# A change to a kernel

A Trainium2 kernel in raw Bass. Each change is traced through the code before it is run; then its result is given, and at the end why.

## The inputs

From the reference program:

~~~python
D_MODEL = 1024
BATCH = 1
SEQ = 128
DEPTH = 2
DEC_BATCH = 1
DEC_SEQ = 256
PAST_LEN = 128
GRID_W = 64
N_HEADS = 8
QK_NOPE = 64
QK_ROPE = 32
QK_DIM = QK_NOPE + QK_ROPE
V_DIM = 64
Q_LORA = 384
KV_LORA = 256
ROPE_THETA = 10000.0
Q_BLOCK = 128
LRU_WIDTH = 1024
LRU_BLOCKS = 8
LRU_BW = LRU_WIDTH // LRU_BLOCKS
CONV_W = 4
LRU_C = 8.0
FF_HIDDEN = -(-8 * D_MODEL // (3 * 256)) * 256
N_MOD = 6
EPS = 1e-6
OFF_KV = Q_LORA
OFF_KR = OFF_KV + KV_LORA
OFF_LX = OFF_KR + QK_ROPE
OFF_LG = OFF_LX + LRU_WIDTH
OFF_MG = OFF_LG + LRU_WIDTH
IN_COLS = OFF_MG + 2 * D_MODEL
kernel_name = "hybrid_mla_rglru_diffusion_step"
~~~

The reference program's inputs, by name, type and shape:

~~~text
x_prompt: float32 [1, 128, 1024]
x_sample: float32 [1, 256, 1024]
cache_ckv: float32 [1, 2, 128, 256]
cache_krope: float32 [1, 2, 128, 32]
state_lru_fwd: float32 [1, 2, 1024]
state_lru_bwd: float32 [1, 2, 1024]
c: float32 [1, 1024]
c_ctx: float32 [1024]
w_mod: float32 [2, 1024, 6144]
b_mod: float32 [2, 6144]
g_pre_mix: float32 [2, 1024]
g_post_mix: float32 [2, 1024]
g_pre_ffn: float32 [2, 1024]
g_post_ffn: float32 [2, 1024]
w_in: float32 [2, 1024, 4768]
g_q: float32 [2, 384]
w_q_up: float32 [2, 384, 768]
g_kv: float32 [2, 256]
w_kv_up: float32 [2, 256, 1024]
w_o_mla: float32 [2, 512, 1024]
conv_w: float32 [2, 4, 1024]
conv_b: float32 [2, 1024]
w_rg: float32 [2, 2, 8, 128, 128]
b_rg: float32 [2, 2, 1024]
w_ig: float32 [2, 2, 8, 128, 128]
b_ig: float32 [2, 2, 1024]
lru_lambda: float32 [2, 2, 1024]
w_o_lru: float32 [2, 1024, 1024]
w_out: float32 [2, 1024, 1024]
w_ffn_in: float32 [2, 1024, 5632]
w_ffn_out: float32 [2, 2816, 1024]
~~~

## The kernel

This version passes the check below. Parts that the changes do not touch are left out, as marked.

~~~python
from contextlib import ExitStack
import numpy as np
import concourse.bass as bass
from concourse import mybir
P = 128
D = 1024
DEPTH = 2
PAST = 128
HEADS = 8
NOPE, ROPE, VD = 64, 32, 64
QK = NOPE + ROPE
QL, KVL = 384, 256
LRU = 1024
FF = 2816
NMOD = 6
GRID_W = 64
EPS = 1e-6
TP, TS = 128, 256
T = TP + TS
TK = T + PAST
C = D // P
FC = FF // P
QC, KC = QL // P, KVL // P
OFF_KV = QL
OFF_KR = OFF_KV + KVL
OFF_LX = OFF_KR + ROPE
OFF_LG = OFF_LX + LRU
OFF_MG = OFF_LG + LRU
SCALE = float(QK) ** -0.5
TINY = 1e-30
F = mybir.dt.float32
FR = mybir.dt.float32r
ALU = mybir.AluOpType
ACT = mybir.ActivationFunctionType
AX = mybir.AxisListType
EXP_LN = "natural_log_exp_and_others"
GROUPS = ((0, slice(0, TP)), (1, slice(TP, T)))
ROWS_A = {}
ROWS_B = {}
# ... lines 40 to 46 left out
        _at += _k
NA = sum(k for _, k in ROWS_A.values())
NB = sum(k for _, k in ROWS_B.values())
MODS = ((4, "lx0", "lx1"), (5, "gg0", "kr"), (6, "qk", "m2a"), (7, "m2b", "m1a"), (8, "m1b", "ol0"), (9, "ol1", "om0"),
        (10, "fi0", "fi1"), (11, "fi2", "fi3"), (0, "fi4", "fi5"), (1, "fi6", "fi7"), (2, "fi8", "fi9"), (3, "fi10", "fo0"))
HOSTED = {host: r for r, host, _ in MODS}
FOLDED = {fold: r for r, _, fold in MODS}
NEXT = range(4)
class Load:
    def __init__(self, job, kc, cols, split, parts):
        self.job, self.kc, self.cols, self.split, self.parts = job, kc, cols, split, parts
def plan_loads():
    loads = []
    def mod(r, quarters):
        for i in quarters:
            loads.append(Load(("mod", r), 2, 512, False, [("rows", "w_mod", 2 * i, 2, r * 512, 512, 0)]))
    def w(job, name, c0, cols=512, chunks=(2, 2, 2, 2), second=None):
        k0 = 0
        for i, kc in enumerate(chunks):
            parts = [("rows", name, k0, kc, c0, cols, 0)]
            if second is not None:
                parts = [("rows", name, k0, kc, c0, cols // 2, 0), ("rows", name, k0, kc, second, cols // 2, cols // 2)]
            loads.append(Load(job, kc, cols, True, parts))
            if job in HOSTED and i in (0, 3):
                mod(HOSTED[job], (0, 1) if i == 0 else (2, 3))
            k0 += kc
    def gates(b):
        for name in ("w_rg", "w_ig"):
            loads.append(Load(f"gates{b}", 2, 512, True, [("gate", name, d, 4 * b, d * 512) for d in range(2)]))
# ... lines 76 to 101 left out
LOADS = plan_loads()
RAW = 3
SPL = 5
MODR = 2
SPLIT = [n for n, x in enumerate(LOADS) if x.split]
MODL = [n for n, x in enumerate(LOADS) if not x.split]
SIDX = {n: i for i, n in enumerate(SPLIT)}
MIDX = {n: i for i, n in enumerate(MODL)}
assert len(SPLIT) % RAW == 0 and len(SPLIT) % SPL == 0 and len(MODL) % MODR == 0, (len(LOADS), len(SPLIT))
def of_job(job):
    return [n for n, x in enumerate(LOADS) if x.job == job]
def pieces(load, dst, src):
    size = load.kc * load.cols
    if load.job[:2] not in ("qn", "kv"):
        return [(dst[:, 0:size], src[:, 0:size])]
    first, head = NOPE, QK if load.job[:2] == "qn" else NOPE + VD
    h = load.cols // head
    d = dst[:, 0:size].rearrange("p (k n) -> p k n", n=load.cols)
    s = src[:, 0:size].rearrange("p (k h e) -> p k h e", k=load.kc, h=h)
    return [(d[:, :, 0:h * first].rearrange("p k (h e) -> p k h e", h=h), s[:, :, :, 0:first]),
            (d[:, :, h * first:].rearrange("p k (h e) -> p k h e", h=h), s[:, :, :, first:])]
class Steps:
    def __init__(self, sem, labels, total):
        self.sem, self.known, self.total = sem, labels, total
        self.count, self.labels = 0, {}
    def step(self, *label, by=1):
        self.count += by
        if label:
            assert label not in self.labels, label
            self.labels[label] = self.count
        return self.sem, by
    def value(self, *label):
        return self.known[label] if self.known else 1
    def also(self, *label):
        self.labels[label] = self.count
def program(nc, A, plan):
    new_plan = {}
    with ExitStack() as ctx:
        def sb(name, shape, dt=F):
            return ctx.enter_context(nc.sbuf_tensor(name, shape, dt))
        def sem(name):
            return ctx.enter_context(nc.semaphore(name))
        def steps(name):
            labels, total = plan.get(name, ({}, 1))
            s = Steps(sem(name), labels, total)
            new_plan[name] = s
            return s
# ... lines 149 to 153 left out
        hh = sb("act_high", [P, C, T], FR)
        hl = sb("act_low", [P, C, T], FR)
        REGION = 2 * FC * T * 4
        arena_at = -(-nc.sbuf_base // 32) * 32
        sb("arena", [P, REGION // 4])
        ybuf = sb("ybuf", [P, C, T])
# ... lines 160 to 178 left out
        partial = sb("mod_partial", [P, 512])
# ... lines 180 to 184 left out
        sq = [sb(f"sq{i}", [P, T]) for i in range(4)]
        t = [sb(f"t{i}", [P, T]) for i in range(2)]
        rstd = sb("rstd", [P, T])
        negmax = sb("negmax", [P, 2])
        psums = sb("psums", [P, 2])
        prec = sb("prec", [P, 2])
        def region(name, at, shape, dt=F):
            return nc.alloc_sbuf_tensor_at(name, shape, dt, offset=arena_at + at)
        TB = T * 4
# ... lines 194 to 203 left out
        m2 = region("merge_lru", 12 * TB, [P, C, T])
# ... lines 205 to 209 left out
        oh = region("o_high", 0, [P, 4, T], FR)
        ol = region("o_low", 4 * TB, [P, 4, T], FR)
        kt = region("k_nope", 28 * TB, [P, 4, TK])
        kr = region("k_rope", 28 * TB + 4 * TK * 4, [P, TK])
# ... lines 214 to 219 left out
        ps = [ctx.enter_context(nc.psum_tensor(f"bank{i}", [P, 512], F)) for i in range(8)]
# ... lines 221 to 229 left out
        PE, AC, VE, GP = tensor_done, scalar_done, vector_done, gpsimd_done
# ... lines 231 to 240 left out
        def in_layer(l):
            def at(s, *label, prev=False):
                return s.sem, l * s.total + s.value(*label) + (0 if prev else s.total)
            return at
        def last(l, s):
            return s.sem, l * s.total + s.count + s.total
        def par_col(name, i):
            rows, off = (ROWS_A, 0) if name in ROWS_A else (ROWS_B, NA)
            return par[:, off + rows[name][0] + i:off + rows[name][0] + i + 1]
        def par_cols(name):
            rows, off = (ROWS_A, 0) if name in ROWS_A else (ROWS_B, NA)
            return par[:, off + rows[name][0]:off + rows[name][0] + rows[name][1]]
        jobs = [("par", [(VE, "par", 1)]), ("st_pre1", [(AC, "rs", "pre1")]),
                ("lx0", [(VE, "conv", 3)]), ("lx1", [(VE, "conv", 7)])]
# ... lines 255 to 257 left out
        jobs += [("qk", [(AC, "qkv", 3)]), ("kr", [(AC, "qkv", 5)]), ("m2a", [(AC, "m2", 3)]),
                 ("st_qkv", [(AC, "rs", "kv")]), ("m2b", [(AC, "m2", 7)]), ("krot", [(VE, "krot")]),
                 ("m1a", [(AC, "m1", 3)]), ("cache", [(VE, "cache")]), ("m1b", [(AC, "m1", 7)]),
                 ("outs", [(AC, "outs")]),
                 ("qn0", [(AC, "qn", 2)]), ("qn1", [(AC, "qn", 5)]), ("kn", [(AC, "kn", 3)]), ("vv", [(AC, "vv", 3)]),
                 ("qrot", [(VE, "qrot")]),
                 ("ol0", [(VE, "mix_lru", 3)]), ("ol1", [(VE, "mix_lru", 7)]),
                 ("attnA", [(AC, "pt", 23)]), ("attnB", [(VE, "o_low", 3)]),
                 ("om0", [(VE, "mix", 3)]), ("om1", [(VE, "mix", 7)]),
                 ("wo0", [(AC, "ysq", "post1", 3)]), ("wo1", [(AC, "ysq", "post1", 7)]), ("st_post1", [(AC, "rs", "post1")]),
                 ("st_pre2", [(AC, "rs", "pre2")])]
# ... lines 269 to 275 left out
                reads.append((VE, "mod", FOLDED[name]))
        names = [n for n, _ in jobs]
        if len(jobs) % 2:
            jobs.insert(names.index("attnA"), ("none", []))
            names = [n for n, _ in jobs]
        set_of = {n: i % 2 for i, (n, _) in enumerate(jobs)}
        def bank(job, b):
            return ps[4 * set_of[job] + b]
        def reads_before(job):
            i = names.index(job)
            k = i - 2
            while not jobs[k][1]:
                k -= 2
            return [(r, k < 0) for r in jobs[k][1]]
        block = ctx.enter_context(nc.Block())
        @block.sync
        def _(sp):
# ... lines 293 to 303 left out
            with sp.Fori(0, DEPTH) as l:
                at = in_layer(l)
                def vector_rows():
                    sp.wait_ge(*at(PE, "par", 1, prev=True))
                    sp.sem_inc(sync_passed, 1)
                    sp.wait_ge(start_pe, 2)
# ... lines 310 to 320 left out
                def cache_rows():
                    sp.wait_ge(*at(PE, "cache", prev=True))
                    sp.sem_inc(sync_passed, 1)
                    sp.dma_start(cache_c[:, :], A["cache_ckv"][0:1, bass.ds(l, 1), :, :].rearrange("b a t d -> (b a t) d")
                                 ).then_inc(*cache_full.step(by=16))
                    for q in range(4):
                        sp.dma_start(cache_k[:, q, :], A["cache_krope"][0:1, bass.ds(l, 1), :, :].rearrange(
                            "b a t d -> (b a t) d")).then_inc(*cache_full.step(by=16))
                    cache_full.also("all")
                def stores():
                    sp.wait_ge(*at(AC, "outs"))
                    sp.sem_inc(sync_passed, 1)
                    sp.dma_start(A["new_ckv"][0:1, bass.ds(l, 1), :, :].rearrange("b a t d -> (b a t) d"), out_c[:, :]
                                 ).then_inc(*stored.step(by=16))
                    sp.dma_start(A["new_krope"][0:1, bass.ds(l, 1), :, :].rearrange("b a t d -> (b a t) d"), out_k[:, :]
                                 ).then_inc(*stored.step(by=16))
                    for d, name in enumerate(("new_lru_fwd", "new_lru_bwd")):
                        sp.dma_start(A[name][0:1, bass.ds(l, 1), :].rearrange("b a (n p) -> (b a n) p", p=P),
                                     out_h[C * d:C * d + C, :]).then_inc(*stored.step(by=16))
                    stored.also("all")
# ... lines 341 to 397 left out
        def _(pe):
            def prologue():
# ... lines 400 to 402 left out
                for c in range(C):
                    if c == 7:
                        pe.wait_ge(start_ac, 1)
                    for a in range(3):
                        ins = nc.tensor.transpose(ps[c][:, a * P:a * P + P], tok[:, a, c * P:c * P + P], ident[:, :])
                    ins.then_inc(start_pe, 1)
                pe.wait_ge(start_mod, 16 * len(NEXT))
                pe.wait_ge(start_ve, C)
                for k in range(C):
                    for r in NEXT:
                        q = (k + r) % 4
                        ins = nc.tensor.matmul(ps[r][32 * q:32 * q + 32, :], cs[:, k, :], first_mod[:, r, k, :], start=k < 4,
                                               stop=k >= 4, skip_group_check=True)
                ins.then_inc(start_pe, 1)
                for r in NEXT:
                    pe.wait_ge(start_ve, C + 1 + r)
                    for g in range(4):
                        ins = nc.tensor.matmul(ps[4][:, 8 * r + 2 * g:8 * r + 2 * g + 2],
                                               tok_flat[:, 512 * r + P * g:512 * r + P * g + P], fold[:, :],
                                               start=r == 0 and g == 0, stop=True, skip_group_check=True)
                ins.then_inc(start_pe, 1)
            tok_flat = ybuf[:, :, :].rearrange("p c t -> p (c t)")
            prologue()
# ... lines 426 to 429 left out
            with pe.Fori(0, DEPTH) as l:
                at = in_layer(l)
                def banks_free(job):
                    for (s, *label), prev in reads_before(job):
                        pe.wait_ge(*at(s, *label, prev=prev))
                def split_job(job, high, low, ready=None, groups=None, after=None):
                    banks_free(job)
                    loads = of_job(job)
                    k = 0
                    total = sum(LOADS[n].kc for n in loads)
                    for i, n in enumerate(loads):
                        load = LOADS[n]
                        s = SIDX[n] % SPL
                        pe.wait_ge(*at(GP, "low", n))
                        view = [w[:, 0:load.kc * load.cols].rearrange("p (k n) -> p k n", n=load.cols) for w in (wh[s], wl[s])]
                        for kk in range(load.kc):
                            if ready is not None:
                                pe.wait_ge(*at(*ready, k))
                            gs = groups or [slice(g * P, g * P + P) for g in range(load.cols // P)]
                            for g, cols in enumerate(gs):
                                o = bank(job, g)[:, 0:T]
                                nc.tensor.matmul(o, view[0][:, kk, cols], high[:, k, :], start=k == 0, stop=False)
                                nc.tensor.matmul(o, view[0][:, kk, cols], low[:, k, :], start=False, stop=False)
                                ins = nc.tensor.matmul(o, view[1][:, kk, cols], high[:, k, :], start=False,
                                                       stop=k == total - 1)
                                if k == total - 1:
                                    ins.then_inc(*PE.step(job, g))
                                elif kk == load.kc - 1 and g == len(gs) - 1:
                                    ins.then_inc(*PE.step())
                            k += 1
                        PE.also("used", n)
                        if job in HOSTED and i in (0, 2):
                            mod_products(HOSTED[job], job, (0, 1) if i == 0 else (2, 3))
                        if job in FOLDED and i == len(loads) - 2:
                            mod_fold(FOLDED[job], job)
                        if after is not None and i in after:
                            after[i]()
                def mod_products(r, job, quarters):
                    for i in quarters:
                        n = of_job(("mod", r))[i]
                        pe.wait_ge(*at(mod_full[MIDX[n] % MODR], "load", n))
                        for kk in range(2):
                            k = 2 * i + kk
                            for b in range(4):
                                q = (k + b) % 4
                                ins = nc.tensor.matmul(bank(job, b)[32 * q:32 * q + 32, T:512], cs[:, k, :],
                                                       modw[MIDX[n] % MODR][:, 512 * kk + P * b:512 * kk + P * b + P],
                                                       start=False, stop=k >= 4, skip_group_check=True)
                        ins.then_inc(*PE.step("used", n))
                def mod_fold(r, job):
                    pe.wait_ge(*at(VE, "partial", r))
                    for g in range(4):
                        ins = nc.tensor.matmul(bank(job, 0)[:, T + 2 * g:T + 2 * g + 2], partial[:, P * g:P * g + P], fold[:, :],
                                               start=False, stop=True, skip_group_check=True)
                    ins.then_inc(*PE.step("fold", r))
                def stat(job, b, c, count, sqlabel):
                    pe.wait_ge(*at(AC, *sqlabel, c))
                    return nc.tensor.matmul(bank(job, b)[:, 0:T], ones[:, :], sq[c % 4][:, :], start=c == 0, stop=c == count - 1)
# ... lines 488 to 492 left out
                for c in range(C):
                    stat("st_pre1", 0, c, C, ("sq", "pre1")).then_inc(*PE.step("st", "pre1", c))
                split_job("lx0", hh, hl, ready=(VE, "h", "pre1"))
                split_job("lx1", hh, hl)
# ... lines 497 to 551 left out
                for j in range(2):
# ... lines 553 to 555 left out
                    for k in range(QC):
# ... lines 557 to 560 left out
                        for g in range(3):
# ... lines 562 to 566 left out
                            if k == QC - 1:
                                ins.then_inc(*PE.step("qn", 3 * j + g))
                            elif k == 1 and g == 2:
                                ins.then_inc(*PE.step("used", n))
                    PE.also("used", n)
                loads = of_job("kv")
                banks_free("kn")
                pe.wait_ge(*at(VE, "ckv_cache"))
                for k, n in enumerate(loads):
                    s = SIDX[n] % SPL
                    pe.wait_ge(*at(GP, "low", n))
                    pe.wait_ge(*at(VE, "ckv", k))
                    for g in range(4):
# ... lines 580 to 584 left out
                        if k == KC - 1:
                            ins.then_inc(*PE.step("kn", g))
                banks_free("vv")
                for g in range(4):
                    for k, n in enumerate(loads):
# ... lines 590 to 595 left out
                        ins = nc.tensor.matmul(o, ch[:, k, tk], wvl, start=False, stop=k == KC - 1)
                    ins.then_inc(*PE.step("vv", g))
                for n in loads:
                    PE.also("used", n)
                banks_free("qrot")
                for j in range(2):
                    pe.wait_ge(*at(AC, "qn", 3 * j + 2))
                    nc.tensor.matmul(bank("qrot", j)[:, 0:TS], rot[:, :], qr[:, j, TP:T], start=True, stop=True
                                     ).then_inc(*PE.step("qrot", j))
                split_job("ol0", hh, hl, ready=(VE, "lru_low"))
                split_job("ol1", hh, hl)
                banks_free("attnA")
                banks_free("attnB")
                pe.wait_ge(*at(VE, "qrot"))
                pe.wait_ge(*at(AC, "vv", 3))
                def scores(s):
                    h, q = divmod(s, 3)
                    if s >= 2:
                        pe.wait_ge(*at(AC, "exp", s - 2))
                    keys = slice(0, TP) if q == 0 else slice(TP, TK)
                    qs = slice(q * P, q * P + P)
                    o = bank("attnA", s % 2)[:, 0:keys.stop - keys.start]
                    half, quad = slice(64 * (h % 2), 64 * (h % 2) + 64), slice(32 * (h % 4), 32 * (h % 4) + 32)
                    nc.tensor.matmul(o, qt[half, h // 2, qs], kt[half, h // 2, keys], start=True, stop=False)
                    nc.tensor.matmul(o, qr[quad, h // 4, qs], kr[quad, keys], start=False, stop=True
                                     ).then_inc(*PE.step("scores", s))
                def turn(s):
                    n = 1 if s % 3 == 0 else 3
                    if s >= 2:
                        pe.wait_ge(*at(AC, "pt", s - 2))
                    pe.wait_ge(*at(VE, "probs", s))
                    for k in range(n):
                        ins = nc.tensor.transpose(bank("attnA", 2 + s % 2)[:, k * P:k * P + P],
                                                  sq[s % 2][:, k * P:k * P + P], ident[:, :])
                    ins.then_inc(*PE.step("turn", s))
                def values(s):
                    h, q = divmod(s, 3)
                    tiles = (0,) if q == 0 else (1, 2, 3)
                    if h % 2 == 0 and h >= 4 and q == 0:
                        pe.wait_ge(*at(VE, "o_low", h // 2 - 2))
                    pe.wait_ge(*at(AC, "pt", s))
                    half = slice(64 * (h % 2), 64 * (h % 2) + 64)
                    o = bank("attnB", (h // 2) % 2)[half, q * P:q * P + P]
                    for j, k in enumerate(tiles):
                        ins = nc.tensor.matmul(o, vv[:, k, h * VD:h * VD + VD], sq[2 + s % 2][:, j * P:j * P + P],
                                               start=j == 0, stop=j == len(tiles) - 1)
                    ins.then_inc(*PE.step("values", s))
                scores(0)
                for s in range(24):
                    if s + 1 < 24:
                        scores(s + 1)
                    turn(s)
                    if s >= 1:
                        values(s - 1)
                values(23)
                split_job("om0", oh, ol, ready=(VE, "o_low"))
                split_job("om1", oh, ol)
                split_job("wo0", hh, hl, ready=(VE, "mix_low"))
                def ysquares(which, chunks):
                    for c in chunks:
                        if c == 0:
                            banks_free(f"st_{which}")
                        stat(f"st_{which}", 0, c, C, ("ysq", which)).then_inc(*PE.step("st", which, c))
# ... lines 659 to 661 left out
                for c in range(C):
                    stat("st_pre2", 0, c, C, ("sq", "pre2")).then_inc(*PE.step("st", "pre2", c))
                for j in range(FC // 2):
                    split_job(f"fi{j}", hh, hl, ready=(VE, "h", "pre2") if j == 0 else None)
                split_job("fo0", hidh, hidl, ready=(VE, "hid_low"))
                split_job("fo1", hidh, hidl, after={2: lambda: ysquares("post2", range(4))})
                ysquares("post2", range(4, C))
            pe.wait_ge(VE.sem, DEPTH * VE.total + VE.value("x", "post2", C - 1))
            for a in range(3):
                for c in range(C):
                    ins = nc.tensor.transpose(ps[2 * a + c // 4][:, (c % 4) * P:(c % 4) * P + P], x[:, c, a * P:a * P + P],
                                              ident[:, :])
                    if c % 4 == 3:
                        ins.then_inc(end_pe, 1)
        @block.scalar
        def _(ac):
# ... lines 678 to 684 left out
            with ac.Fori(0, DEPTH) as l:
                at = in_layer(l)
                made = [0]
                def highs(job, ahead=2):
                    upto = SIDX[of_job(job)[-1]] + ahead
                    while made[0] <= min(upto, len(SPLIT) - 1):
                        m = made[0]
                        n = SPLIT[m]
                        ac.wait_ge(*at(raw_full[m % RAW], "load", n))
                        ac.wait_ge(*at(PE, "used", SPLIT[m - SPL], prev=m < SPL))
                        for high, w in pieces(LOADS[n], wh[m % SPL], raw[m % RAW]):
                            nc.scalar.activation(high, w, ACT.Copy).then_inc(*AC.step())
                        AC.also("high", n)
                        made[0] += 1
                def squares(which, of, label, prev=False):
                    for c in range(C):
                        ac.wait_ge(*at(VE, *label, c, prev=prev))
                        if c >= 4:
                            ac.wait_ge(*at(PE, "st", which, c - 4))
                        nc.scalar.activation(sq[c % 4][:, :], of[:, c, :], ACT.Square).then_inc(*AC.step("sq", which, c))
                def inverse_root(which, src, n):
                    nc.scalar.activation(rstd[:, :], src[:, 0:T], ACT.Ln, scale=1.0 / n, bias=epsc[:, 0:1]
                                         ).then_inc(*AC.step("rs", which))
                    ac.wait_ge(*last(l, AC))
                    nc.scalar.activation(rstd[:, :], rstd[:, :], ACT.Exp, scale=-0.5).then_inc(*AC.step("rstd", which))
                def make_high(dst, src, label, *out):
                    ac.wait_ge(*label)
                    nc.scalar.activation(dst, src, ACT.Copy).then_inc(*AC.step(*out))
# ... lines 713 to 759 left out
                    def root(e):
                        d, j = e
                        ac.wait_ge(*at(VE, "lnroot", 4 * b + j, d))
                        nc.scalar.activation(tau[:, d, j, :], tau[:, d, j, :], ACT.Exp, scale=0.5, bias=epsc[:, 2:3]
                                             ).then_inc(*AC.step("root", 4 * b + j, d))
# ... lines 765 to 799 left out
                def merge(job, dst, c0, label):
                    highs(job)
                    for b in range(4):
                        ac.wait_ge(*at(PE, job, b))
                        nc.scalar.activation(dst[:, c0 + b, :], bank(job, b)[:, 0:T], ACT.Sigmoid
                                             ).then_inc(*AC.step(label, c0 + b))
# ... lines 806 to 819 left out
                for k in range(KC):
                    nc.scalar.activation(ch[:, k, T:TK], bank("cache", 0)[:, k * P:k * P + P], ACT.Copy).then_inc(*AC.step())
                AC.also("cache_high")
                merge("m1b", m1, 4, "m1")
                for c in range(C):
                    make_high(hh[:, c, :], t[c % 2][:, :], at(VE, "lru_full", c), "lru_high", c)
                ac.wait_ge(*at(PE, "outs"))
                nc.scalar.activation(out_c[:, :], bank("outs", 0)[:, 0:KVL], ACT.Copy).then_inc(*AC.step())
                nc.scalar.activation(out_k[:, :], bank("outs", 1)[:, P - ROPE:P], ACT.Copy).then_inc(*AC.step())
                nc.scalar.activation(out_h[:, :], bank("outs", 2)[0:2 * C, 0:P], ACT.Copy).then_inc(*AC.step("outs"))
                highs("qn1")
                ac.wait_ge(*at(VE, "ckv", KC - 1))
# ... lines 832 to 837 left out
                for g in range(4):
                    ac.wait_ge(*at(PE, "kn", g))
                    nc.scalar.activation(kt[:, g, :], bank("kn", g)[:, :], ACT.Copy).then_inc(*AC.step("kn", g))
                highs("kv")
                for g in range(4):
                    ac.wait_ge(*at(PE, "vv", g))
                    nc.scalar.activation(vv[:, g, :], bank("vv", g)[:, :], ACT.Copy).then_inc(*AC.step("vv", g))
                highs("ol1")
                def turned(s):
                    n = 1 if s % 3 == 0 else 3
                    ac.wait_ge(*at(PE, "turn", s))
                    if s >= 2:
                        ac.wait_ge(*at(PE, "values", s - 2))
                    nc.scalar.activation(sq[2 + s % 2][:, 0:n * P], bank("attnA", 2 + s % 2)[:, 0:n * P], ACT.Copy
                                         ).then_inc(*AC.step("pt", s))
                def out_high(g):
                    ac.wait_ge(*at(PE, "values", 6 * g + 5))
                    nc.scalar.activation(oh[:, g, :], bank("attnB", g % 2)[:, 0:T], ACT.Copy).then_inc(*AC.step("o_high", g))
                for s in range(24):
                    n = TP if s % 3 == 0 else TK - TP
                    ac.wait_ge(*at(VE, "max", s))
                    if s >= 2:
                        ac.wait_ge(*at(PE, "turn", s - 2))
                        ac.wait_ge(*at(VE, "probs", s - 2))
                    nc.scalar.activation(sq[s % 2][:, 0:n], bank("attnA", s % 2)[:, 0:n], ACT.Exp, bias=negmax[:, s % 2:s % 2 + 1],
                                         accum_out=psums[:, s % 2:s % 2 + 1]).then_inc(*AC.step("exp", s))
                    if s >= 1:
                        turned(s - 1)
                    if s >= 8 and (s - 8) % 6 == 0:
                        out_high((s - 8) // 6)
                turned(23)
                out_high(3)
                highs("om1")
                for c in range(C):
                    make_high(hh[:, c, :], ybuf[:, c, :], at(VE, "mix", c), "mix_high", c)
                def y_out(jobs2, which):
                    for c in range(C):
# ... lines 875 to 877 left out
                        ac.wait_ge(*at(PE, job, c % 4))
                        nc.scalar.activation(ybuf[:, c, :], bank(job, c % 4)[:, 0:T], ACT.Copy).then_inc(*AC.step("y", which, c))
                        if c >= 4:
                            ac.wait_ge(*at(PE, "st", which, c - 4))
# ... lines 882 to 892 left out
                for j in range(FC // 2):
                    highs(f"fi{j}")
                    for g in range(2):
                        c = 2 * j + g
                        ac.wait_ge(*at(PE, f"fi{j}", g))
                        if c >= 4:
                            ac.wait_ge(*at(VE, "hid", c - 4))
                        nc.scalar.activation(sq[c % 4][:, :], bank(f"fi{j}", g)[:, 0:T], ACT.Silu).then_inc(*AC.step("silu", c))
                    for g in range(2):
                        c = 2 * j + g
# ... lines 903 to 908 left out
        def _(ve):
# ... lines 910 to 923 left out
            with ve.Fori(0, DEPTH) as l:
                at = in_layer(l)
                def own():
                    ve.wait_ge(*last(l, VE))
# ... lines 928 to 930 left out
                def scalar_reads(job):
                    for s, *label in jobs_reads[job]:
                        if s is AC:
                            ve.wait_ge(*at(s, *label))
                def mod_partial(r):
                    job = host_of[r]
                    ve.wait_ge(*at(PE, job, 3))
                    scalar_reads(job)
                    for b in range(4):
                        ins = nc.vector.tensor_copy(partial[:, P * b:P * b + P], bank(job, b)[:, T:512])
                        ins.then_inc(*VE.step(*(("partial", r) if b == 3 else ())))
                def mod_result(r):
                    job = fold_of[r]
                    ve.wait_ge(*at(PE, "fold", r))
                    ve.wait_ge(*at(PE, job, 0))
                    scalar_reads(job)
                    o = bank(job, 0)[:, T:T + 8].rearrange("p (g c) -> p g c", c=2)
                    if r in NEXT:
                        nc.vector.tensor_copy(mod[:, 4 * r:4 * r + 4, :], o).then_inc(*VE.step("mod", r))
                    else:
                        bias = par[:, 4 * r:4 * r + 4].rearrange("p (g a) -> p g a", a=1).to_broadcast([P, 4, 2])
                        nc.vector.tensor_tensor(mod[:, 4 * r:4 * r + 4, :], o, bias, ALU.add).then_inc(*VE.step("mod", r))
                def vec2(name):
                    return par_cols(name).rearrange("p (g a) -> p g a", a=1).to_broadcast([P, C, 2])
                def gain(dst, m, name, one, label):
                    own()
                    nc.vector.scalar_tensor_tensor(out=dst[:, :, :], in0=mod[:, m * C:m * C + C, :], scalar=one, in1=vec2(name),
                                                   op0=ALU.add, op1=ALU.mult).then_inc(*VE.step(*label))
                def normalise(which, dst_scale, shift):
                    ve.wait_ge(*at(AC, "rstd", which))
                    def low(c):
                        ve.wait_ge(*at(AC, "hh", which, c))
                        nc.vector.tensor_tensor(hl[:, c, :], t[c % 2][:, :], hh[:, c, :].bitcast(F), ALU.subtract
                                                ).then_inc(*VE.step("h", which, c))
# ... lines 965 to 976 left out
                def residual(which, gains):
                    ve.wait_ge(*at(AC, "rstd", which))
                    nc.vector.tensor_tensor(t[0][:, :], ybuf[:, 0, :], rstd[:, :], ALU.mult).then_inc(*VE.step())
                    for c in range(C):
                        if c + 1 < C:
                            if c >= 1:
                                own()
                            nc.vector.tensor_tensor(t[(c + 1) % 2][:, :], ybuf[:, c + 1, :], rstd[:, :], ALU.mult
                                                    ).then_inc(*VE.step())
                        own()
                        for g, toks in GROUPS:
                            nc.vector.scalar_tensor_tensor(out=x[:, c, toks], in0=t[c % 2][:, toks], scalar=gains[:, c, g:g + 1],
                                                           in1=x[:, c, toks], op0=ALU.mult, op1=ALU.add).then_inc(*VE.step())
                        VE.also("x", which, c)
# ... lines 991 to 1019 left out
                def xc_low(c):
                    ve.wait_ge(*at(AC, "xc_high", c))
                    nc.vector.tensor_tensor(xcl[:, c % 2, :], xc[:, c, :], xch[:, c % 2, :].bitcast(F), ALU.subtract
                                            ).then_inc(*VE.step("xc_low", c))
# ... lines 1024 to 1067 left out
                    def lnroot(c, j, d, e):
                        ve.wait_ge(*at(AC, "lns", c, d))
                        nc.vector.tensor_tensor(tau[:, d, j, :], sq[e % 4][:, :], tau[:, d, j, :], ALU.subtract
                                                ).then_inc(*VE.step("lnroot", c, d))
# ... lines 1072 to 1103 left out
                ve.wait_ge(*at(PE, "krot"))
                nc.vector.tensor_copy(kr[:, 0:TP], bank("krot", 0)[:, 0:TP]).then_inc(*VE.step())
                nc.vector.tensor_tensor(kr[:, TP:T], bank("krot", 0)[:, TP:T], cos[:, :], ALU.mult).then_inc(*VE.step())
                nc.vector.tensor_tensor(t[0][:, 0:TS], bank("krot", 1)[:, 0:TS], sin[:, :], ALU.mult).then_inc(*VE.step("krot"))
                own()
                nc.vector.tensor_tensor(kr[:, TP:T], kr[:, TP:T], t[0][:, 0:TS], ALU.add).then_inc(*VE.step())
                ve.wait_ge(*at(AC, "cache_high"))
                for k in range(KC):
                    nc.vector.tensor_tensor(cl[:, k, T:TK], bank("cache", 0)[:, k * P:k * P + P], ch[:, k, T:TK].bitcast(F),
                                            ALU.subtract).then_inc(*VE.step())
                VE.also("ckv_cache")
                nc.vector.tensor_copy(kr[:, T:TK], bank("cache", 1)[:, 0:P]).then_inc(*VE.step("cache"))
                mod_result(7)
                ve.wait_ge(*at(PE, "m1b", 3))
                def lru_low(c):
                    ve.wait_ge(*at(AC, "lru_high", c))
                    nc.vector.tensor_tensor(hl[:, c, :], t[c % 2][:, :], hh[:, c, :].bitcast(F), ALU.subtract
                                            ).then_inc(*VE.step("lru_low", c))
                for c in range(C):
                    own()
                    nc.vector.tensor_tensor(t[c % 2][:, :], lruh[:, c, :], ybuf[:, c, :], ALU.mult).then_inc(*VE.step("lru_full", c))
                    if c >= 1:
                        lru_low(c - 1)
                lru_low(C - 1)
                mod_partial(8)
                for j in range(2):
                    ve.wait_ge(*at(PE, "qrot", j))
                    own()
                    nc.vector.tensor_tensor(t[j][:, 0:TS], bank("qrot", j)[:, 0:TS], sin[:, :], ALU.mult).then_inc(*VE.step())
                    nc.vector.tensor_tensor(qr[:, j, TP:T], qr[:, j, TP:T], cos[:, :], ALU.mult).then_inc(*VE.step())
                    own()
                    nc.vector.tensor_tensor(qr[:, j, TP:T], qr[:, j, TP:T], t[j][:, 0:TS], ALU.add).then_inc(*VE.step())
                VE.also("qrot")
                for c in range(C):
                    ve.wait_ge(*at(PE, f"ol{c // 4}", c % 4))
                    nc.vector.tensor_tensor(ybuf[:, c, :], bank(f"ol{c // 4}", c % 4)[:, 0:T], m2[:, c, :], ALU.mult
                                            ).then_inc(*VE.step("mix_lru", c))
                    if c == 3:
                        mod_result(8)
                mod_partial(9)
                def divide(s):
                    n = TP if s % 3 == 0 else TK - TP
                    ve.wait_ge(*at(AC, "exp", s))
                    nc.vector.reciprocal(prec[:, s % 2:s % 2 + 1], psums[:, s % 2:s % 2 + 1]).then_inc(*VE.step())
                    own()
                    nc.vector.tensor_scalar(sq[s % 2][:, 0:n], sq[s % 2][:, 0:n], prec[:, s % 2:s % 2 + 1], None, ALU.mult
                                            ).then_inc(*VE.step("probs", s))
                def out_low(g):
                    ve.wait_ge(*at(AC, "o_high", g))
                    nc.vector.tensor_tensor(ol[:, g, :], bank("attnB", g % 2)[:, 0:T], oh[:, g, :].bitcast(F), ALU.subtract
                                            ).then_inc(*VE.step("o_low", g))
                for s in range(24):
                    n = TP if s % 3 == 0 else TK - TP
                    ve.wait_ge(*at(PE, "scores", s))
                    nc.vector.tensor_reduce(negmax[:, s % 2:s % 2 + 1], bank("attnA", s % 2)[:, 0:n], AX.X, ALU.max, negate=True
                                            ).then_inc(*VE.step("max", s))
                    if s >= 1:
                        divide(s - 1)
                    if s >= 9 and (s - 9) % 6 == 0:
                        out_low((s - 9) // 6)
                divide(23)
                out_low(3)
                def mix_low(c):
                    ve.wait_ge(*at(AC, "mix_high", c))
                    nc.vector.tensor_tensor(hl[:, c, :], ybuf[:, c, :], hh[:, c, :].bitcast(F), ALU.subtract
                                            ).then_inc(*VE.step("mix_low", c))
                for c in range(C):
# ... lines 1171 to 1175 left out
                    own()
                    nc.vector.tensor_tensor(ybuf[:, c, :], ybuf[:, c, :], t[c % 2][:, :], ALU.add).then_inc(*VE.step("mix", c))
                    if c >= 1:
                        mix_low(c - 1)
                    if c == 3:
                        mod_result(9)
                mix_low(C - 1)
                gain(gain1, 2, "g_post_mix", 0.0, ("gain1",))
                own()
                residual("post1", gain1)
                gain(scale2, 4, "g_pre_ffn", 1.0, ("scale2",))
                own()
                normalise("pre2", scale2, 3)
                def hid_low(c):
                    ve.wait_ge(*at(AC, "hid_high", c))
                    nc.vector.tensor_tensor(hidl[:, c, :], t[c % 2][:, :], hidh[:, c, :].bitcast(F), ALU.subtract
                                            ).then_inc(*VE.step("hid_low", c))
# ... lines 1193 to 1218 left out
_INS = ["x_prompt", "x_sample", "cache_ckv", "cache_krope", "state_lru_fwd", "state_lru_bwd", "c", "c_ctx", "w_mod", "b_mod",
        "g_pre_mix", "g_post_mix", "g_pre_ffn", "g_post_ffn", "w_in", "g_q", "w_q_up", "g_kv", "w_kv_up", "w_o_mla",
        "conv_w", "conv_b", "w_rg", "b_rg", "w_ig", "b_ig", "lru_lambda", "w_o_lru", "w_out", "w_ffn_in", "w_ffn_out"]
_OUTS = [("y_prompt", (1, TP, D)), ("y_sample", (1, TS, D)), ("new_ckv", (1, DEPTH, TP, KVL)),
         ("new_krope", (1, DEPTH, TP, ROPE)), ("new_lru_fwd", (1, DEPTH, LRU)), ("new_lru_bwd", (1, DEPTH, LRU))]
def constants():
# ... lines 1225 to 1229 left out
    ang = np.tile(ang.T, (2 * P // ROPE, 1))
    half = ROPE // 2
# ... lines 1232 to 1236 left out
    return {"ident": np.eye(P, dtype=np.float32), "rot": np.kron(np.eye(k, dtype=np.float32), turn),
            "rep": np.tile(np.eye(ROPE, dtype=np.float32), (k, k)), "reprot": np.tile(turn, (k, k)),
            "fold": np.tile(np.eye(32, 2, dtype=np.float32), (P // 32, 1)), "cos": np.cos(ang).astype(np.float32), "sin": np.sin(ang).astype(np.float32)}
def tensors(nc, arrays):
    A = {n: nc.dram_tensor(f"in_{n}", a.shape, F, kind="ExternalInput").ap() for n, a in arrays.items()}
    A.update({n: nc.dram_tensor(f"out_{n}", shape, F, kind="ExternalOutput").ap() for n, shape in _OUTS})
    return A
def kernel(**inputs):
    import concourse.bacc as _bacc
    from concourse.bass_utils import run_bass_kernel_spmd as _run
    arrays = {n: np.ascontiguousarray(inputs[n]) for n in _INS}
    arrays.update(constants())
    plan = {}
    for _ in range(2):
        nc = _bacc.Bacc("TRN2", target_bir_lowering=False, num_devices=1)
        plan = program(nc, tensors(nc, arrays), plan)
    r = _run(nc, [{f"in_{n}": a for n, a in arrays.items()}], core_ids=[0])
    return tuple(r.results[0][f"out_{n}"] for n, _ in _OUTS)
~~~

## The check

Each version is built for the chip and then run in the instruction-level simulator with its race detector on. The run must end, and the outputs must be finite and agree with the reference within bounds. A version can fail by a data race, a semaphore race, a deadlock, NaN or inf, wrong values, a read of memory that it has not written, or a refusal by the build. The simulator fills memory that was never written with NaN and refuses most reads of bytes that still belong to an earlier tile.

## Change 1, to the kernel above

~~~diff
--- before.py
+++ after.py
@@ -261,8 +261,8 @@
                  ("outs", [(AC, "outs")]),
                  ("qn0", [(AC, "qn", 2)]), ("qn1", [(AC, "qn", 5)]), ("kn", [(AC, "kn", 3)]), ("vv", [(AC, "vv", 3)]),
                  ("qrot", [(VE, "qrot")]),
-                 ("ol0", [(VE, "mix_lru", 3)]), ("ol1", [(VE, "mix_lru", 7)]),
-                 ("attnA", [(AC, "pt", 23)]), ("attnB", [(VE, "o_low", 3)]),
+                 ("attn", [(AC, "pt", 23), (VE, "o_low", 3)]), ("ol0", [(VE, "mix_lru", 3)]), ("none", []),
+                 ("ol1", [(VE, "mix_lru", 7)]),
                  ("om0", [(VE, "mix", 3)]), ("om1", [(VE, "mix", 7)]),
                  ("wo0", [(AC, "ysq", "post1", 3)]), ("wo1", [(AC, "ysq", "post1", 7)]), ("st_post1", [(AC, "rs", "post1")]),
                  ("st_pre2", [(AC, "rs", "pre2")])]
@@ -276,7 +276,7 @@
                 reads.append((VE, "mod", FOLDED[name]))
         names = [n for n, _ in jobs]
         if len(jobs) % 2:
-            jobs.insert(names.index("attnA"), ("none", []))
+            jobs.insert(names.index("attn"), ("none", []))
             names = [n for n, _ in jobs]
         set_of = {n: i % 2 for i, (n, _) in enumerate(jobs)}
         def bank(job, b):
@@ -432,7 +432,7 @@
                 def banks_free(job):
                     for (s, *label), prev in reads_before(job):
                         pe.wait_ge(*at(s, *label, prev=prev))
-                def split_job(job, high, low, ready=None, groups=None, after=None):
+                def split_job(job, high, low, ready=None, groups=None, after=None, between=None):
                     banks_free(job)
                     loads = of_job(job)
                     k = 0
@@ -456,8 +456,11 @@
                                     ins.then_inc(*PE.step(job, g))
                                 elif kk == load.kc - 1 and g == len(gs) - 1:
                                     ins.then_inc(*PE.step())
+                                if kk == load.kc - 1 and g == len(gs) - 1:
+                                    PE.also("used", n)
+                                if between is not None:
+                                    between(len(gs) * k + g, len(gs) * total)
                             k += 1
-                        PE.also("used", n)
                         if job in HOSTED and i in (0, 2):
                             mod_products(HOSTED[job], job, (0, 1) if i == 0 else (2, 3))
                         if job in FOLDED and i == len(loads) - 2:
@@ -602,10 +605,7 @@
                     pe.wait_ge(*at(AC, "qn", 3 * j + 2))
                     nc.tensor.matmul(bank("qrot", j)[:, 0:TS], rot[:, :], qr[:, j, TP:T], start=True, stop=True
                                      ).then_inc(*PE.step("qrot", j))
-                split_job("ol0", hh, hl, ready=(VE, "lru_low"))
-                split_job("ol1", hh, hl)
-                banks_free("attnA")
-                banks_free("attnB")
+                banks_free("attn")
                 pe.wait_ge(*at(VE, "qrot"))
                 pe.wait_ge(*at(AC, "vv", 3))
                 def scores(s):
@@ -614,39 +614,49 @@
                         pe.wait_ge(*at(AC, "exp", s - 2))
                     keys = slice(0, TP) if q == 0 else slice(TP, TK)
                     qs = slice(q * P, q * P + P)
-                    o = bank("attnA", s % 2)[:, 0:keys.stop - keys.start]
+                    o = bank("attn", s % 2)[:, 0:keys.stop - keys.start]
                     half, quad = slice(64 * (h % 2), 64 * (h % 2) + 64), slice(32 * (h % 4), 32 * (h % 4) + 32)
                     nc.tensor.matmul(o, qt[half, h // 2, qs], kt[half, h // 2, keys], start=True, stop=False)
                     nc.tensor.matmul(o, qr[quad, h // 4, qs], kr[quad, keys], start=False, stop=True
                                      ).then_inc(*PE.step("scores", s))
                 def turn(s):
                     n = 1 if s % 3 == 0 else 3
-                    if s >= 2:
-                        pe.wait_ge(*at(AC, "pt", s - 2))
+                    if s >= 1:
+                        pe.wait_ge(*at(AC, "pt", s - 1))
                     pe.wait_ge(*at(VE, "probs", s))
                     for k in range(n):
-                        ins = nc.tensor.transpose(bank("attnA", 2 + s % 2)[:, k * P:k * P + P],
+                        ins = nc.tensor.transpose(bank("attn", 2)[:, k * P:k * P + P],
                                                   sq[s % 2][:, k * P:k * P + P], ident[:, :])
                     ins.then_inc(*PE.step("turn", s))
                 def values(s):
                     h, q = divmod(s, 3)
                     tiles = (0,) if q == 0 else (1, 2, 3)
-                    if h % 2 == 0 and h >= 4 and q == 0:
-                        pe.wait_ge(*at(VE, "o_low", h // 2 - 2))
+                    if h % 2 == 0 and h >= 2 and q == 0:
+                        pe.wait_ge(*at(VE, "o_low", h // 2 - 1))
                     pe.wait_ge(*at(AC, "pt", s))
                     half = slice(64 * (h % 2), 64 * (h % 2) + 64)
-                    o = bank("attnB", (h // 2) % 2)[half, q * P:q * P + P]
+                    o = bank("attn", 3)[half, q * P:q * P + P]
                     for j, k in enumerate(tiles):
                         ins = nc.tensor.matmul(o, vv[:, k, h * VD:h * VD + VD], sq[2 + s % 2][:, j * P:j * P + P],
                                                start=j == 0, stop=j == len(tiles) - 1)
                     ins.then_inc(*PE.step("values", s))
-                scores(0)
-                for s in range(24):
-                    if s + 1 < 24:
-                        scores(s + 1)
+                def attention_step(s):
+                    if s + 2 < 24:
+                        scores(s + 2)
                     turn(s)
                     if s >= 1:
                         values(s - 1)
+                def attention_steps(first):
+                    def between(i, count):
+                        if (i + 1) * 11 // count > i * 11 // count:
+                            attention_step(first + i * 11 // count)
+                    return between
+                scores(0)
+                scores(1)
+                split_job("ol0", hh, hl, ready=(VE, "lru_low"), between=attention_steps(0))
+                attention_step(11)
+                attention_step(12)
+                split_job("ol1", hh, hl, between=attention_steps(13))
                 values(23)
                 split_job("om0", oh, ol, ready=(VE, "o_low"))
                 split_job("om1", oh, ol)
@@ -842,29 +852,31 @@
                 for g in range(4):
                     ac.wait_ge(*at(PE, "vv", g))
                     nc.scalar.activation(vv[:, g, :], bank("vv", g)[:, :], ACT.Copy).then_inc(*AC.step("vv", g))
-                highs("ol1")
+                highs("ol0", ahead=0)
                 def turned(s):
                     n = 1 if s % 3 == 0 else 3
                     ac.wait_ge(*at(PE, "turn", s))
                     if s >= 2:
                         ac.wait_ge(*at(PE, "values", s - 2))
-                    nc.scalar.activation(sq[2 + s % 2][:, 0:n * P], bank("attnA", 2 + s % 2)[:, 0:n * P], ACT.Copy
+                    nc.scalar.activation(sq[2 + s % 2][:, 0:n * P], bank("attn", 2)[:, 0:n * P], ACT.Copy
                                          ).then_inc(*AC.step("pt", s))
                 def out_high(g):
                     ac.wait_ge(*at(PE, "values", 6 * g + 5))
-                    nc.scalar.activation(oh[:, g, :], bank("attnB", g % 2)[:, 0:T], ACT.Copy).then_inc(*AC.step("o_high", g))
+                    nc.scalar.activation(oh[:, g, :], bank("attn", 3)[:, 0:T], ACT.Copy).then_inc(*AC.step("o_high", g))
                 for s in range(24):
                     n = TP if s % 3 == 0 else TK - TP
                     ac.wait_ge(*at(VE, "max", s))
                     if s >= 2:
                         ac.wait_ge(*at(PE, "turn", s - 2))
                         ac.wait_ge(*at(VE, "probs", s - 2))
-                    nc.scalar.activation(sq[s % 2][:, 0:n], bank("attnA", s % 2)[:, 0:n], ACT.Exp, bias=negmax[:, s % 2:s % 2 + 1],
+                    nc.scalar.activation(sq[s % 2][:, 0:n], bank("attn", s % 2)[:, 0:n], ACT.Exp, bias=negmax[:, s % 2:s % 2 + 1],
                                          accum_out=psums[:, s % 2:s % 2 + 1]).then_inc(*AC.step("exp", s))
                     if s >= 1:
                         turned(s - 1)
-                    if s >= 8 and (s - 8) % 6 == 0:
-                        out_high((s - 8) // 6)
+                    if s >= 7 and (s - 7) % 6 == 0:
+                        out_high((s - 7) // 6)
+                    if s % 3 == 1:
+                        highs("ol0", ahead=1 + s // 3)
                 turned(23)
                 out_high(3)
                 highs("om1")
@@ -1134,13 +1146,11 @@
                     own()
                     nc.vector.tensor_tensor(qr[:, j, TP:T], qr[:, j, TP:T], t[j][:, 0:TS], ALU.add).then_inc(*VE.step())
                 VE.also("qrot")
-                for c in range(C):
-                    ve.wait_ge(*at(PE, f"ol{c // 4}", c % 4))
-                    nc.vector.tensor_tensor(ybuf[:, c, :], bank(f"ol{c // 4}", c % 4)[:, 0:T], m2[:, c, :], ALU.mult
-                                            ).then_inc(*VE.step("mix_lru", c))
-                    if c == 3:
-                        mod_result(8)
-                mod_partial(9)
+                def mix_lru(b):
+                    for c in range(4 * b, 4 * b + 4):
+                        ve.wait_ge(*at(PE, f"ol{b}", c % 4))
+                        nc.vector.tensor_tensor(ybuf[:, c, :], bank(f"ol{b}", c % 4)[:, 0:T], m2[:, c, :], ALU.mult
+                                                ).then_inc(*VE.step("mix_lru", c))
                 def divide(s):
                     n = TP if s % 3 == 0 else TK - TP
                     ve.wait_ge(*at(AC, "exp", s))
@@ -1150,19 +1160,24 @@
                                             ).then_inc(*VE.step("probs", s))
                 def out_low(g):
                     ve.wait_ge(*at(AC, "o_high", g))
-                    nc.vector.tensor_tensor(ol[:, g, :], bank("attnB", g % 2)[:, 0:T], oh[:, g, :].bitcast(F), ALU.subtract
+                    nc.vector.tensor_tensor(ol[:, g, :], bank("attn", 3)[:, 0:T], oh[:, g, :].bitcast(F), ALU.subtract
                                             ).then_inc(*VE.step("o_low", g))
                 for s in range(24):
                     n = TP if s % 3 == 0 else TK - TP
                     ve.wait_ge(*at(PE, "scores", s))
-                    nc.vector.tensor_reduce(negmax[:, s % 2:s % 2 + 1], bank("attnA", s % 2)[:, 0:n], AX.X, ALU.max, negate=True
+                    nc.vector.tensor_reduce(negmax[:, s % 2:s % 2 + 1], bank("attn", s % 2)[:, 0:n], AX.X, ALU.max, negate=True
                                             ).then_inc(*VE.step("max", s))
+                    if s >= 8 and (s - 8) % 6 == 0:
+                        out_low((s - 8) // 6)
                     if s >= 1:
                         divide(s - 1)
-                    if s >= 9 and (s - 9) % 6 == 0:
-                        out_low((s - 9) // 6)
+                    if s == 12:
+                        mix_lru(0)
+                        mod_result(8)
                 divide(23)
                 out_low(3)
+                mix_lru(1)
+                mod_partial(9)
                 def mix_low(c):
                     ve.wait_ge(*at(AC, "mix_high", c))
                     nc.vector.tensor_tensor(hl[:, c, :], ybuf[:, c, :], hh[:, c, :].bitcast(F), ALU.subtract
~~~

### Trace

1. The hunks, in order.
- Jobs: `attnA`/`attnB` become one job `attn`, before `ol0`; a `none` sits between `ol0` and `ol1`. PSUM sets are affected.
- The parity insertion looks up `attn`.
- `split_job` gains `between`; `PE.also("used", n)` moves inside the g loop.
- PE: attention steps run inside `ol0` and `ol1`; scores run two ahead, `turn` uses bank 2 only, and `values` uses bank 3 only.
- ACT: `highs("ol1")` becomes `highs("ol0", ahead=0)` plus paced `highs` at s % 3 == 1; `out_high` moves one trip earlier.
- DVE: `mix_lru(0)` and `mod_result(8)` move to s == 12, `mix_lru(1)` and `mod_partial(9)` after the loop; `out_low` comes earlier, before `divide`.

2. Sets. Four entries replace four, so the total's parity is unchanged. `attn` gets set p, `ol0` 1-p, `none` p, `ol1` 1-p, `om0` p. `reads_before("ol1")` reaches `ol0` (`mix_lru` 3 and the fold's read); `reads_before("om0")` skips `none` and reaches `attn`, with `pt` 23 and `o_low` 3. If a `none` precedes `attn`, `ol0` skips it to `vv`; otherwise it finds `qrot`. Interleaved attention and `ol` matmuls therefore use disjoint banks.

3. Pacing. count = 4*8 = 32. The condition `(i + 1) * 11 // count > i * 11 // count` fires at i = 2, 5, 8, 11, 14, 17, 20, 23, 26, 29, 31. `ol0` carries steps 0 to 10, steps 11 and 12 follow, and `ol1` carries 13 to 23. Step 23 runs `values(22)`, then `values(23)` closes. Every step occurs once.

4. Are the single banks protected? `scores(s+2)` waits `exp` s, itself after `max` s, before rewriting bank s % 2. `turn(s)` waits `pt` s-1 for bank 2. `values(6)`, with h = 2, waits `o_low` 0, which follows `o_high` 0; `values(12)` waits `o_low` 1. No PSUM bank is read by one engine while PE writes it. `start=True` clears has_written bits over a bank and its quadrants, as the Trainium skill's PSUM page states, but each values group finishes before the next begins, so no open sum is lost.

5. Does the earlier `out_low` block DVE? At s = 8 it needs `o_high` 0, issued in ACT trip 7 after `values(5)` in PE step 6. Step 6 needs `probs` 6, from DVE trip 7. This chain moves forward. At s = 14, `o_high` 1 comes from ACT trip 13, before that trip's `highs`. That is also satisfied.

6. Does `mix_lru(0)` at s = 12 block? Trip 12 already waited for `scores` 12, from step 10 at i = 31, after `ol0` group 3 was issued. `fold` 8 was issued at load 2. `mod_partial(8)` precedes the loop. `ol1` needs `mix_lru` 3 and `mod` 8; both come from trip 12. `mod_partial(9)` overwrites `partial` after `mod_result(8)` has waited for `fold` 8. No cycle is found here.

7. The moved `used` label. It follows the last matmul's increment in the load, for both `PE.step()` and `PE.step(job, g)`, and precedes `between`. Its count therefore excludes the increments of an attention step that `between` starts at that matmul.

8. Split slots in ACT's paced `highs`. Let L be the index of `ol0`'s last load, with SPL = 5. Trips 1, 4, 7, 10 permit L+1 to L+4, the four `ol1` loads. At trip 4, L+2 waits for `ol0`'s first load, used at i = 7. `exp` 4 already required step 2 at i = 8, so it is past. At trip 10, L+4 waits for the third load, used at i = 23, while `turned(9)` needed step 9. At trip 13, L+5 waits for the fourth, used at i = 31, before step 10. The `wh`/`wl` slots do not block.

9. Can the raw data for L+5 arrive at trip 13? `ahead=1 + s // 3` is 5. In job order L+5 is `om0`'s first load. ACT executes `ac.wait_ge(*at(raw_full[m % RAW], "load", n))`. Printed `w()` adds the modulation loads of a host after chunks 0 and 3: `mod(HOSTED[job], (0, 1) if i == 0 else (2, 3))`. `ol1` hosts row 9, so `LOADS` reads: `ol1` 0, mod9 q0, q1, `ol1` 1, 2, 3, mod9 q2, q3, then `om0` 0. The issue loop and the remaining body of `plan_loads` are left out; the single interleaved list implies one in-order stream, but the printed lines do not prove it.

10. What frees mod9 q2's place? MODR = 2, so q2 reuses q0's `modw` buffer, which PE reads in `mod_products(9, "ol1", (0, 1))`. That call sits after the whole load i = 0 of `ol1`, after global i = 7. Until then `("used", q0)` is not reached, q2 cannot be issued, and in one stream `om0` 0 waits behind it.

11. Can PE reach that call while ACT sits in trip 13's `highs`? Step 13 fires at i = 2: `scores(15)` needs `exp` 13, done; `pt` 12 was done by `turned(12)`; `probs` 13 comes from DVE trip 14, whose `out_low(1)` has `o_high` 1. Step 13 passes. Step 14 fires at i = 5, before `mod_products`. Its `scores(16)` executes `pe.wait_ge(*at(AC, "exp", s - 2))` with s = 16, so `exp` 14. ACT issues `exp` 14 in trip 14, behind trip 13's `highs`.

12. The cycle, then: ACT waits for raw `om0` 0; the stream waits to reuse q0's buffer; PE must pass step 14 to use q0; step 14 waits for `exp` 14; ACT cannot reach it. No timing alters this order. The old code let `highs("ol1")` run two loads ahead too, but PE then did all of `ol1` without needing anything later from ACT, so q0 was consumed.

13. Other reuse. `oh` at arena 0 to 4 TB and `ol` at 4 to 8 TB do not meet `m2` at 12 to 20 TB. Before attention PE waits for DVE `qrot`, which is after every `lru_full` and `lru_low`. `hh` is rewritten only after `mix`, behind `mix_lru(1)` and its wait for `ol1` group 3. No race appears.

14. Weighing: banks, labels and data order close. The remaining fault is the cycle at ACT trip 13, certain if the loads are issued in `LOADS` order from one queue; only a separate issuer for modulation loads, in unprinted lines, would break it. The forecast is a deadlock in the first layer's attention, with ACT on `om0`'s first raw load and PE on `exp` 14.

Verdict before the run: it deadlocks (chance of passing: 24 in 100).

### Result

The version deadlocked.

~~~text
DeadlockException: Deadlock detected!
simulate(): machine quiescent with 15 timeline(s) still parked — deadlock:
  Core 0: SP waits for PE, PE waits for ACT, ACT waits for SP.
  The program has branches, so an instruction said to be still to come may never run.
  Core 0: SP is stuck at I-868 (EventSemaphore, just before kernel.py:364): tensor_done (Sem100) is 644 and must be >= 649. PE I-2684 (Matmult, kernel.py:493) adds 1 on each pass of its loop, and PE is stuck in that loop at I-4829; 433 more instructions would add to it.
  Core 0: PE is stuck at I-4829 (Matmult, kernel.py:619): scalar_done (Sem101) is 829 and must be >= 831. ACT I-7895 (Activation, kernel.py:706) adds 1 on each pass of its loop, and ACT is stuck in that loop at I-9196; 517 more instructions would add to it.
  Core 0: ACT is stuck at I-9196 (RegisterAlu, just before kernel.py:706): raw_full0 (Sem104) is 1328 and must be >= 1344. SP I-108 (DMACopy, kernel.py:364) adds 16 on each pass of its loop, and SP is stuck in that loop at I-868; 61 more instructions would add to it.
  Core 0: DVE is stuck at I-11445 (Reciprocal, kernel.py:1157): scalar_
~~~

## Trying a fix

Step 12 found this cycle. ACT needs raw_full0 1344; its next high would make scalar_done 830 and exp 14 831, PE's wait. PE's scores, turn, values, load and q0 increments carry 644 to SP's 649. Moving the paced call one trip later puts exp 14 and pt 13 first.

~~~diff
--- before.py
+++ after.py
@@ -876,5 +876,5 @@
                     if s >= 7 and (s - 7) % 6 == 0:
                         out_high((s - 7) // 6)
-                    if s % 3 == 1:
+                    if s % 3 == 2:
                         highs("ol0", ahead=1 + s // 3)
                 turned(23)
~~~

The request for L+5 now comes in trip 14, after exp 14 and pt 13. With probs 14 from DVE trip 15, PE passes step 14 and consumes q0 and q1 before step 15. The other requests also come one trip later: L+4 in trip 11, still before ol1, and L+8 in trip 23, after its slot is free. The main risk is a hidden fault in the left-out issue order or in code beyond the attention. Chance of passing: 88 in 100.

The patched version passed the check.

The pass confirms that the waits no longer form a cycle once the paced `highs` stands at s % 3 == 2. The patch cures the fault: `om0`'s first load is asked for behind `exp` 14 and `pt` 13, the last things PE needs from ACT before it frees row 9's first buffers. All interleaving stays, and each paced prefetch comes one trip later. The patched version was not run on a chip.

## Why change 1 failed

The rule comes from the code and the message: an in-order wait must not depend on work queued behind it in the same engine. In the passing kernel both `ol1` and `highs("ol1")` ran before attention, so PE's modulation reads inside `ol1` needed no `exp`, and the stream could reach `om0`. The same waits would hang a chip (not run).

The trace in hindsight. The forecast was right, by the real cause. Steps 10 to 12 decided it: the buffer held by q0, step 14 at i = 5 of `ol1`, and `exp` 14 behind trip 13's `highs`.

Step 9 rested on the left-out SP loop and on part of `plan_loads`. The message settles that doubt: SP is stuck on PE while ACT waits for SP, so one in-order stream carries both kinds of load. The low chance kept for a separate issuer is gone. No second fault was named, and the patched version showed none.

To carry over. When attention steps are interleaved into a matmul job and another engine prefetches beyond that job, list every load ahead of the prefetched one in the single DMA stream. Check that the buffer each needs is freed without the prefetching engine's later work.
